# Batched double prefix sum for the first three matrices, with a reworked last-group path and merged constants

A Trainium2 kernel in Tile, reviewed for correctness before it was run.

## The reference

~~~python
import numpy as np
def setup_inputs():
    B, H, W = 4, 4224, 4224
    return {"x": np.random.randn(B, H, W).astype(np.float32)}
def reference(x):
    B, H, W = x.shape
    ps = np.cumsum(np.cumsum(x, axis=1), axis=2)
    N = min(H, W)
    diag = np.diagonal(ps, axis1=1, axis2=2)
    return np.cumsum(diag, axis=1).astype(np.float32)
import numpy as _np_drawn
_drawn = setup_inputs
def setup_inputs():
    _np_drawn.random.seed(240568524)
    return _drawn()
~~~

## The kernel before

This version passed the check below.

~~~python
from contextlib import ExitStack
import concourse.bass as bass
import concourse.tile as tile
from concourse import bass_utils, mybir
from concourse._compat import with_exitstack
FP32 = mybir.dt.float32
BF16 = mybir.dt.bfloat16
I32 = mybir.dt.int32
AX = mybir.AxisListType
ALU = mybir.AluOpType
ACT = mybir.ActivationFunctionType
@with_exitstack
def kernel_body(
    ctx: ExitStack,
    tc: tile.TileContext,
    x: bass.AP,
    out: bass.AP,
):
    nc = tc.nc
    B, H, W = x.shape
    N = H
    P = 128
    F = 3
    F2 = 2 * F
    GW = P * F
    NG = N // GW
    LB = B - 1
    LG = NG - 1
    T0 = LG * GW
    TB = N - P
    NBUF = 3
    NS = NG // 2
    consts = ctx.enter_context(tc.tile_pool(name="consts", bufs=1))
    strips = ctx.enter_context(tc.tile_pool(name="strips", bufs=NBUF))
    mup = ctx.enter_context(tc.tile_pool(name="mup", bufs=1))
    dumpool = ctx.enter_context(tc.tile_pool(name="dump", bufs=1))
    smalls = ctx.enter_context(tc.tile_pool(name="smalls", bufs=2))
    last = ctx.enter_context(tc.tile_pool(name="last", bufs=1))
    psum_d = ctx.enter_context(
        tc.tile_pool(name="psum_d", bufs=2, space=bass.MemoryType.PSUM)
    )
    psum_s = ctx.enter_context(
        tc.tile_pool(name="psum_s", bufs=1, space=bass.MemoryType.PSUM)
    )
    ctx.enter_context(tc.manual_schedule())
    HC = 528
    src_a = x[LB, T0:TB, :].rearrange("(h p) w -> p h w", p=P)
    head = last.tile([P, 2, HC], FP32, name="head")
    nc.sync.dma_start(out=head, in_=src_a[:, :, N - HC : N])
    def strip_tile():
        return strips.tile([P, F2, N], BF16, name="strip")
    def load_rows(o, b, r0):
        f = o.shape[1]
        nc.gpsimd.dma_start(
            out=o, in_=x[b, r0 : r0 + f * P, :].rearrange("(p f) w -> p f w", f=f)
        )
    prefetched = []
    for i in range(NBUF):
        t = strip_tile()
        load_rows(t, 0, i * F2 * P)
        prefetched.append(t)
    sel = consts.tile([P, 2 * NG - 1], BF16, name="sel")
    nc.vector.memset(sel, 0.0)
    nc.vector.memset(sel[:, NG - 1 : NG], 1.0)
    def upper_mask(f):
        um = consts.tile([P, f, f * P], BF16, name=f"um{f}")
        nc.vector.memset(um, 1.0)
        nc.gpsimd.affine_select(
            out=um,
            in_=um,
            compare_op=ALU.is_gt,
            fill=0.0,
            base=0,
            pattern=[[-1, f], [1, f * P]],
            channel_multiplier=-f,
        )
        return um
    um6 = upper_mask(F2)
    um3 = upper_mask(F)
    um1 = consts.tile([P, GW], BF16, name="um1")
    nc.vector.memset(um1, 1.0)
    nc.gpsimd.affine_select(
        out=um1,
        in_=um1,
        compare_op=ALU.is_gt,
        fill=0.0,
        base=0,
        pattern=[[1, GW]],
        channel_multiplier=-1,
    )
    ident = consts.tile([P, P], FP32, name="ident")
    nc.vector.memset(ident, 1.0)
    nc.gpsimd.affine_select(
        out=ident,
        in_=ident,
        compare_op=ALU.is_equal,
        fill=0.0,
        base=0,
        pattern=[[-1, P]],
        channel_multiplier=1,
    )
    HP = P // 2
    halves = consts.tile([P, HP], FP32, name="halves")
    nc.vector.tensor_add(out=halves, in0=ident[:, :HP], in1=ident[:, HP:])
    ones_row = consts.tile([NG, GW], FP32, name="ones_row")
    nc.vector.memset(ones_row, 1.0)
    def counted(name, rows, width, pieces):
        ti = consts.tile([P, GW], I32, name="counted")[:rows, :width]
        for c0, c1, base, step, cm in pieces:
            nc.gpsimd.iota(
                ti[:, c0:c1],
                pattern=[[step, c1 - c0]],
                base=base,
                channel_multiplier=cm,
            )
        tf = consts.tile([rows, width], FP32, name=name)
        nc.gpsimd.tensor_copy(out=tf, in_=ti)
        return tf
    to_end = counted("to_end", NG, GW, [(0, GW, GW, -1, 0)])
    def between_groups(name, turned):
        t0 = 1 if turned else 0
        earlier = consts.tile([NG, NG], FP32, name="earlier" + name)
        nc.gpsimd.memset(earlier, 1.0)
        pieces = [(t0, NG, -GW * (1 - t0), GW, -GW)]
        if turned:
            pieces.append((0, 1, GW * LG, GW, -GW))
        apart = counted("apart" + name, NG, NG, pieces)
        for t in (earlier, apart):
            nc.gpsimd.affine_select(
                out=t[:, t0:NG],
                in_=t[:, t0:NG],
                compare_op=ALU.is_gt,
                fill=0.0,
                base=t0,
                pattern=[[1, NG - t0]],
                channel_multiplier=-1,
            )
            if turned:
                nc.gpsimd.memset(t[0:1, :], 0.0)
        return earlier, apart
    order_whole = between_groups("_w", False)
    order_last = between_groups("_l", True)
    weights = counted("weights", P, GW, [(0, GW, 1, 1, -1)])
    nc.gpsimd.affine_select(
        out=weights,
        in_=weights,
        compare_op=ALU.is_ge,
        fill=0.0,
        base=0,
        pattern=[[1, GW]],
        channel_multiplier=-1,
    )
    R = P // 4
    steps = consts.tile([P, P], I32, name="steps")
    nc.gpsimd.iota(steps, pattern=[[4, P]], base=7, channel_multiplier=-1)
    nc.vector.tensor_single_scalar(
        out=steps, in_=steps, scalar=2, op=ALU.arith_shift_right
    )
    weights4 = consts.tile([P, P], FP32, name="weights4")
    nc.vector.tensor_scalar_max(out=weights4, in0=steps, scalar1=0.0)
    ident_h = consts.tile([P, P], BF16, name="ident_h")
    nc.vector.tensor_copy(out=ident_h, in_=ident)
    def matmul(o, lhsT, rhs, start=False):
        nc.tensor.matmul(
            o, lhsT=lhsT, rhs=rhs, start=start, stop=False, skip_group_check=True
        )
    weights4_h = consts.tile([P, P], BF16, name="weights4_h")
    nc.vector.tensor_copy(out=weights4_h, in_=weights4)
    ones_col = consts.tile([P, 1], FP32, name="ones_col")
    nc.vector.memset(ones_col, 1.0)
    def fold_in(o, src, c0, c1, w, start=False):
        for c in range(c0, c1, w):
            matmul(o, ident_h, src[..., c : c + w], start=start and c == c0)
    def act_sum(acc, src):
        w = src.shape[-1]
        dump = dumpool.tile([P, 2176], BF16, name="dump")
        nc.scalar.activation(
            out=dump[:, :w], in_=src, func=ACT.Copy, accum_out=acc
        )
    def row_sums(acc, src):
        nc.vector.reduce_sum(out=acc, in_=src, axis=AX.X)
    pairs = []
    def pair_sum(acc, src):
        w = src.shape[-1] // 2
        pair = last.tile([P, 288], FP32, name=f"pair{len(pairs)}")
        pairs.append(pair)
        nc.vector.scalar_tensor_tensor(
            out=pair[:, :w],
            in0=src[:, :w],
            scalar=1.0,
            in1=src[:, w:],
            op0=ALU.mult,
            op1=ALU.add,
            accum_out=acc,
        )
    def masked(o, i, m, acc):
        nc.vector.scalar_tensor_tensor(
            out=o,
            in0=i,
            scalar=1.0,
            in1=m,
            op0=ALU.mult,
            op1=ALU.mult,
            accum_out=acc,
        )
    def scalar_cols(r0):
        return r0 * 9 // 16 // 32 * 32
    rows6, rows3 = [], []
    for i in range(2):
        rows6.append(consts.tile([P, NG + 1, F2], FP32, name=f"rows6_{i}"))
        rows3.append(consts.tile([P, NG, F], FP32, name=f"rows3_{i}"))
        nc.vector.memset(rows6[i], 0.0)
        nc.vector.memset(rows3[i], 0.0)
    asum = last.tile([P, 2, 5], FP32, name="asum")
    dtot = last.tile([P, 1], FP32, name="dtot")
    hs = last.tile([P, 3], FP32, name="hs")
    hu = last.tile([P, 3], FP32, name="hu")
    hmu = last.tile([P, 3, GW], BF16, name="hmu")
    row_sums(hs[:, 0:2], head)
    for h in range(2):
        w = GW - h * P
        masked(hmu[:, h, :w], head[:, h, HC - w : HC], um1[:, :w], hu[:, h : h + 1])
    nc.vector.tensor_sub(out=asum[:, :, 0], in0=hs[:, 0:2], in1=hu[:, 0:2])
    for b in range(B):
        whole = b < LB
        t0 = 0 if whole else 1
        r6, r3 = rows6[b % 2], rows3[b % 2]
        d = psum_d.tile([NG, GW], FP32, name="d")
        first = [True]
        if not whole:
            nc.vector.memset(r6, 0.0)
            nc.vector.memset(r3, 0.0)
        def row_of(j):
            return (j + t0) % NG
        def columns(j, lo, hi, rhs):
            k = row_of(j)
            matmul(
                d[:, lo:hi], sel[:, NG - 1 - k : 2 * NG - 1 - k], rhs, start=first[0]
            )
            first[0] = False
        def add_up(strip, f, r0, acc, um, wp=0, ws=None):
            nw = f * P // GW
            g = r0 // GW
            hi = r0 + f * P
            for j in range(g + nw, NG):
                for q in range(f):
                    columns(j, 0, GW, strip[:, q, j * GW : (j + 1) * GW])
            if ws is None:
                ws = scalar_cols(r0)
            mu = mup.tile([P, f, f * P], BF16, name=f"mu{f}")
            block = strip[:, :, r0:hi]
            nc.vector.tensor_mul(out=mu, in0=block, in1=um)
            nc.vector.tensor_sub(out=block, in0=block, in1=mu)
            for q in range(f):
                for h in range(nw):
                    columns(g + h, 0, GW, mu[:, q, h * GW : (h + 1) * GW])
                if ws > wp:
                    act_sum(acc[:, q, 0:1], strip[:, q, wp:ws])
            row_sums(acc[:, :, 1], strip[:, :, ws:hi])
        acc6 = smalls.tile([P, NS, F2, 2], FP32, name="acc6")
        acc3 = smalls.tile([P, 2, F, 2], FP32, name="acc3")
        nc.vector.memset(acc6[:, 0, :, 0], 0.0)
        def sum_up(acc):
            nc.vector.tensor_add(
                out=acc[..., 1], in0=acc[..., 1], in1=acc[..., 0]
            )
        ns = NS if whole else NS - 1
        for s in range(ns):
            strip = prefetched.pop(0) if prefetched else None
            if strip is None:
                strip = strip_tile()
                load_rows(strip, b, s * F2 * P)
            add_up(strip, F2, s * F2 * P, acc6[:, s], um6)
            if not whole and s == 0:
                diag_b = last.tile([P, P], BF16, name="diag_b")
                nc.gpsimd.dma_start(out=diag_b, in_=x[b, TB:N, TB:N])
            if not whole and s == 1:
                row_sums(hs[:, 2:3], diag_b)
                masked(hmu[:, 2, :P], diag_b, um1[:, :P], hu[:, 2:3])
                nc.vector.tensor_sub(out=dtot, in0=hs[:, 2:3], in1=hu[:, 2:3])
                for h in range(3):
                    columns(LG, h * P, GW, hmu[:, h, : GW - h * P])
        a6 = acc6[:, :ns]
        sum_up(a6)
        for h in range(2):
            ps = slice(h * HP, (h + 1) * HP)
            k = row_of(h)
            nc.vector.tensor_copy(
                out=r6[ps, k : k + 2 * ns : 2, :], in_=a6[ps, :, :, 1]
            )
        strip = strip_tile()
        if whole:
            load_rows(strip[:, :F], b, T0)
            add_up(strip[:, :F], F, T0, acc3[:, 0], um3)
            sum_up(acc3[:, 0])
            nc.vector.tensor_copy(out=r3[:, LG, :], in_=acc3[:, 0, :, 1])
        else:
            for h in range(2):
                load_rows(strip[:, h * F : h * F + F], b, T0 - (2 - h) * GW)
            add_up(strip[:, :F], F, T0 - 2 * GW, acc3[:, 0], um3)
            sum_up(acc3[:, 0])
            nc.vector.tensor_copy(out=r3[:, row_of(LG - 2), :], in_=acc3[:, 0, :, 1])
            fold_g = psum_s.tile([P, F, 160], FP32, name="fold")
            wp, ws = 1280, 1280 + 1536
            fold_in(fold_g, strip[:, F:], 0, wp, 160, start=True)
            parts = last.tile([P, F, 3], FP32, name="parts")
            add_up(strip[:, F:], F, T0 - GW, parts, um3, wp, ws)
            row_sums(parts[:, :, 2], fold_g)
            row_sums(r3[:, row_of(LG - 1), :], parts)
        for q in range(F2):
            matmul(d[:, q : GW : F2], r6[:, :NG, q], halves)
        for q in range(F):
            matmul(d[:, q : GW : F], r3[:, :, q], ident)
        if not whole:
            strip = strip_tile()
            part_a = strip[:, 0:2]
            part_b = strip[:, 2, :TB].rearrange("p (s c) -> p s c", s=4)
            acuts = [(1536, N - HC), (0, 1536)]
            for c0, c1 in acuts:
                nc.gpsimd.dma_start(out=part_a[:, :, c0:c1], in_=src_a[:, :, c0:c1])
            CB = TB // 4
            bcut = 768
            for sb, c0, c1 in (
                (0, 0, CB),
                (1, 0, CB),
                (2, 0, CB),
                (3, 0, bcut),
                (3, bcut, CB),
            ):
                r0 = TB + sb * R
                nc.gpsimd.dma_start(
                    out=part_b[:, sb, c0:c1],
                    in_=x[b, r0 : r0 + R, :TB].rearrange("r (k c) -> r k c", k=4)[
                        :, :, c0:c1
                    ],
                )
            fold_a = psum_s.tile([P, 2, 256], FP32, name="fold_a")
            c0, c1 = acuts[0]
            cp, ca = c0 + 768, c0 + 768 + 1152
            fold_in(fold_a, part_a, c0, cp, 256, start=True)
            for h in range(2):
                act_sum(asum[:, h, 1:2], part_a[:, h, cp:ca])
            row_sums(asum[:, :, 2], part_a[:, :, ca:c1])
        pu = smalls.tile([NG, 2], FP32, name="pu")
        c12 = smalls.tile([NG, 2, GW], FP32, name="c12")
        row_sums(pu[:, 0:1], d)
        masked(c12[:, 1, :], d, to_end, pu[:, 1:2])
        earlier, apart = order_whole if whole else order_last
        carry_ps = psum_s.tile([NG, 2], FP32, name="carry_ps")
        matmul(carry_ps, earlier, pu, start=True)
        matmul(carry_ps[:, 1:2], apart, pu[:, 0:1])
        carry = smalls.tile([NG, 2], FP32, name="carry")
        nc.vector.tensor_copy(out=carry, in_=carry_ps)
        for i, src in enumerate((d, c12[:, 0, :])):
            nc.vector.tensor_tensor_scan(
                out=c12[:, i, :],
                data0=ones_row,
                data1=src,
                initial=carry[:, i : i + 1],
                op0=ALU.mult,
                op1=ALU.add,
            )
        j1 = NG - t0
        nc.sync.dma_start(
            out=out[b, : j1 * GW].rearrange("(g i) -> g i", i=GW),
            in_=c12[t0:NG, 1, :],
        )
        if whole:
            continue
        c0, c1 = acuts[1]
        cp = c0 + 768
        fold_in(fold_a, part_a, c0, cp, 256)
        for h in range(2):
            act_sum(asum[:, h, 3:4], part_a[:, h, cp:c1])
        row_sums(asum[:, :, 4], fold_a)
        arows = last.tile([P, 2], FP32, name="arows")
        row_sums(arows, asum)
        M0 = 2 * P
        E0 = GW - R
        fin = psum_s.tile([1, GW], FP32, name="fin")
        fin_e = psum_s.tile([1, R], FP32, name="fin_e")
        yl = last.tile([1, GW], FP32, name="yl")
        def weigh(rows, w, r0, start=False):
            matmul(fin[:, r0:], rows, w[:, : GW - r0], start=start)
        def finish(c0, c1):
            nc.vector.tensor_add(
                out=yl[:, c0:c1], in0=fin[:, c0:c1], in1=c12[0:1, 1, c0:c1]
            )
        by_ps = psum_s.tile([P, P], FP32, name="fold")
        for c in range(0, CB, P):
            matmul(by_ps, part_b[:, 0, c : c + P], weights4_h, start=c == 0)
        by = last.tile([P, P], FP32, name="by")
        nc.scalar.copy(out=by, in_=by_ps)
        weigh(dtot, weights, M0, start=True)
        weigh(ones_col, by, M0)
        weigh(arows[:, 0:1], weights, 0)
        weigh(arows[:, 1:2], weights, P)
        bsum = last.tile([P, 2, 2], FP32, name="bsum")
        for k, ca in ((0, 512), (1, 448)):
            act_sum(bsum[:, k, 0:1], part_b[:, k + 1, :ca])
            pair_sum(bsum[:, k, 1:2], part_b[:, k + 1, ca:])
        finish(0, M0)
        for k in range(2):
            for i in (1, 0):
                weigh(bsum[:, k, i : i + 1], weights4, M0 + (k + 1) * R)
        esum = last.tile([P, 3], FP32, name="esum")
        act_sum(esum[:, 0:1], part_b[:, 3, :320])
        pair_sum(esum[:, 1:2], part_b[:, 3, 320:bcut])
        pair_sum(esum[:, 2:3], part_b[:, 3, bcut:])
        for k in (1, 0, 2):
            matmul(fin_e, esum[:, k : k + 1], weights4[:, :R], start=k == 1)
        finish(M0, GW)
        nc.sync.dma_start(
            out=out[b, T0 : T0 + E0].unsqueeze(0), in_=yl[:, :E0]
        )
        ye = last.tile([1, R], FP32, name="ye")
        nc.vector.tensor_add(out=ye, in0=fin_e, in1=yl[:, E0:])
        nc.sync.dma_start(out=out[b, T0 + E0 : N].unsqueeze(0), in_=ye)
_INS = ['x']
_OUTS = [((4, 4224), 'float32')]
def kernel(**inputs):
    import numpy as _np
    import concourse.bacc as _bacc
    import concourse.tile as _tile
    from concourse import mybir as _mybir
    from concourse.bass_utils import run_bass_kernel_spmd as _run
    nc = _bacc.Bacc("TRN2", target_bir_lowering=False, num_devices=1)
    arrays, args = {}, []
    for name in _INS:
        a = _np.ascontiguousarray(inputs[name])
        if a.dtype.kind in "iu":
            a = a.astype(_np.int64)
        arrays[f"in_{name}_dram"] = a
        args.append(nc.dram_tensor(f"in_{name}_dram", a.shape, _mybir.dt.from_np(a.dtype), kind="ExternalInput").ap())
    for i, (shape, dtype) in enumerate(_OUTS):
        dt = _mybir.dt.from_np(_np.dtype(dtype))
        args.append(nc.dram_tensor(f"out_{i}_dram", shape, dt, kind="ExternalOutput").ap())
    with _tile.TileContext(nc) as tc:
        kernel_body(tc, *args)
    r = _run(nc, [arrays], core_ids=[0])
    got = tuple(r.results[0][f"out_{i}_dram"] for i in range(len(_OUTS)))
    return got[0]
~~~

## The change

The kernel forms the doubly accumulated diagonal of the 2-D prefix sum by collecting, for each index, the entries whose larger coordinate equals it, and then scanning twice. This version gathers the first three matrices into one 33-row PSUM accumulator, so that the carry matmuls, both scans and the store run once for all three instead of once per matrix. For the last matrix it loads the whole 384-wide corner block in fp32 at the start, limits the streamed tail to 3840 columns, and splits the final accumulator into two banks so that one part can be finished early. Constants that share a fill value are merged into common tiles to save memsets.

~~~diff
--- before.py
+++ after.py
@@ -29,25 +29,28 @@
     T0 = LG * GW
     TB = N - P
     NBUF = 3
     NS = NG // 2
+    NW = NG * LB
     consts = ctx.enter_context(tc.tile_pool(name="consts", bufs=1))
     strips = ctx.enter_context(tc.tile_pool(name="strips", bufs=NBUF))
     mup = ctx.enter_context(tc.tile_pool(name="mup", bufs=1))
     dumpool = ctx.enter_context(tc.tile_pool(name="dump", bufs=1))
     smalls = ctx.enter_context(tc.tile_pool(name="smalls", bufs=2))
     last = ctx.enter_context(tc.tile_pool(name="last", bufs=1))
     psum_d = ctx.enter_context(
-        tc.tile_pool(name="psum_d", bufs=2, space=bass.MemoryType.PSUM)
+        tc.tile_pool(name="psum_d", bufs=1, space=bass.MemoryType.PSUM)
     )
     psum_s = ctx.enter_context(
         tc.tile_pool(name="psum_s", bufs=1, space=bass.MemoryType.PSUM)
     )
     ctx.enter_context(tc.manual_schedule())
-    HC = 528
-    src_a = x[LB, T0:TB, :].rearrange("(h p) w -> p h w", p=P)
-    head = last.tile([P, 2, HC], FP32, name="head")
-    nc.sync.dma_start(out=head, in_=src_a[:, :, N - HC : N])
+    HC = GW
+    NH = N - HC
+    src = x[LB, T0:N, :].rearrange("(h p) w -> p h w", p=P)
+    src_a = src[:, 0:2, :]
+    head = last.tile([P, F, HC], FP32, name="head")
+    nc.sync.dma_start(out=head, in_=src[:, :, NH:N])
     def strip_tile():
         return strips.tile([P, F2, N], BF16, name="strip")
     def load_rows(o, b, r0):
         f = o.shape[1]
@@ -58,14 +61,15 @@
     for i in range(NBUF):
         t = strip_tile()
         load_rows(t, 0, i * F2 * P)
         prefetched.append(t)
-    sel = consts.tile([P, 2 * NG - 1], BF16, name="sel")
+    sel = consts.tile([P, 2 * NW - 1], BF16, name="sel")
     nc.vector.memset(sel, 0.0)
-    nc.vector.memset(sel[:, NG - 1 : NG], 1.0)
-    def upper_mask(f):
-        um = consts.tile([P, f, f * P], BF16, name=f"um{f}")
-        nc.vector.memset(um, 1.0)
+    nc.vector.memset(sel[:, NW - 1 : NW], 1.0)
+    um_all = consts.tile([P, (F2 * F2 + F * F + F) * P], BF16, name="um")
+    nc.vector.memset(um_all, 1.0)
+    def upper_mask(f, c0):
+        um = um_all[:, c0 : c0 + f * f * P].rearrange("p (q c) -> p q c", q=f)
         nc.gpsimd.affine_select(
             out=um,
             in_=um,
             compare_op=ALU.is_gt,
@@ -74,12 +78,11 @@
             pattern=[[-1, f], [1, f * P]],
             channel_multiplier=-f,
         )
         return um
-    um6 = upper_mask(F2)
-    um3 = upper_mask(F)
-    um1 = consts.tile([P, GW], BF16, name="um1")
-    nc.vector.memset(um1, 1.0)
+    um6 = upper_mask(F2, 0)
+    um3 = upper_mask(F, F2 * F2 * P)
+    um1 = um_all[:, (F2 * F2 + F * F) * P :]
     nc.gpsimd.affine_select(
         out=um1,
         in_=um1,
         compare_op=ALU.is_gt,
@@ -87,10 +90,13 @@
         base=0,
         pattern=[[1, GW]],
         channel_multiplier=-1,
     )
-    ident = consts.tile([P, P], FP32, name="ident")
-    nc.vector.memset(ident, 1.0)
+    ones_all = consts.tile([P, P + 1 + GW], FP32, name="ones_all")
+    nc.vector.memset(ones_all, 1.0)
+    ident = ones_all[:, :P]
+    ones_col = ones_all[:, P : P + 1]
+    ones_row = ones_all[:NW, P + 1 :]
     nc.gpsimd.affine_select(
         out=ident,
         in_=ident,
         compare_op=ALU.is_equal,
@@ -100,11 +106,9 @@
         channel_multiplier=1,
     )
     HP = P // 2
     halves = consts.tile([P, HP], FP32, name="halves")
-    nc.vector.tensor_add(out=halves, in0=ident[:, :HP], in1=ident[:, HP:])
-    ones_row = consts.tile([NG, GW], FP32, name="ones_row")
-    nc.vector.memset(ones_row, 1.0)
+    nc.gpsimd.tensor_add(out=halves, in0=ident[:, :HP], in1=ident[:, HP:])
     def counted(name, rows, width, pieces):
         ti = consts.tile([P, GW], I32, name="counted")[:rows, :width]
         for c0, c1, base, step, cm in pieces:
             nc.gpsimd.iota(
@@ -115,32 +119,44 @@
             )
         tf = consts.tile([rows, width], FP32, name=name)
         nc.gpsimd.tensor_copy(out=tf, in_=ti)
         return tf
-    to_end = counted("to_end", NG, GW, [(0, GW, GW, -1, 0)])
-    def between_groups(name, turned):
+    to_end = counted("to_end", NW, GW, [(0, GW, GW, -1, 0)])
+    def between_groups(name, n, turned):
         t0 = 1 if turned else 0
-        earlier = consts.tile([NG, NG], FP32, name="earlier" + name)
+        rows = n * NG
+        earlier = consts.tile([rows, rows], FP32, name="earlier" + name)
         nc.gpsimd.memset(earlier, 1.0)
-        pieces = [(t0, NG, -GW * (1 - t0), GW, -GW)]
+        pieces = [(t0, rows, -GW * (1 - t0), GW, -GW)]
         if turned:
             pieces.append((0, 1, GW * LG, GW, -GW))
-        apart = counted("apart" + name, NG, NG, pieces)
+        apart = counted("apart" + name, rows, rows, pieces)
         for t in (earlier, apart):
             nc.gpsimd.affine_select(
-                out=t[:, t0:NG],
-                in_=t[:, t0:NG],
+                out=t[:, t0:],
+                in_=t[:, t0:],
                 compare_op=ALU.is_gt,
                 fill=0.0,
                 base=t0,
-                pattern=[[1, NG - t0]],
+                pattern=[[1, rows - t0]],
                 channel_multiplier=-1,
             )
+            if n > 1:
+                tb = t.rearrange("k (b m) -> k b m", b=n)
+                nc.gpsimd.affine_select(
+                    out=tb,
+                    in_=tb,
+                    compare_op=ALU.is_ge,
+                    fill=0.0,
+                    base=0,
+                    pattern=[[-NG, n], [0, NG]],
+                    channel_multiplier=1,
+                )
             if turned:
                 nc.gpsimd.memset(t[0:1, :], 0.0)
         return earlier, apart
-    order_whole = between_groups("_w", False)
-    order_last = between_groups("_l", True)
+    order_whole = between_groups("_w", LB, False)
+    order_last = between_groups("_l", 1, True)
     weights = counted("weights", P, GW, [(0, GW, 1, 1, -1)])
     nc.gpsimd.affine_select(
         out=weights,
         in_=weights,
@@ -165,10 +181,8 @@
             o, lhsT=lhsT, rhs=rhs, start=start, stop=False, skip_group_check=True
         )
     weights4_h = consts.tile([P, P], BF16, name="weights4_h")
     nc.vector.tensor_copy(out=weights4_h, in_=weights4)
-    ones_col = consts.tile([P, 1], FP32, name="ones_col")
-    nc.vector.memset(ones_col, 1.0)
     def fold_in(o, src, c0, c1, w, start=False):
         for c in range(c0, c1, w):
             matmul(o, ident_h, src[..., c : c + w], start=start and c == c0)
     def act_sum(acc, src):
@@ -205,39 +219,37 @@
         )
     def scalar_cols(r0):
         return r0 * 9 // 16 // 32 * 32
     rows6, rows3 = [], []
-    for i in range(2):
-        rows6.append(consts.tile([P, NG + 1, F2], FP32, name=f"rows6_{i}"))
-        rows3.append(consts.tile([P, NG, F], FP32, name=f"rows3_{i}"))
+    for i, n in enumerate((NW, NG)):
+        rows6.append(consts.tile([P, n + 1, F2], FP32, name=f"rows6_{i}"))
+        rows3.append(consts.tile([P, n, F], FP32, name=f"rows3_{i}"))
         nc.vector.memset(rows6[i], 0.0)
         nc.vector.memset(rows3[i], 0.0)
-    asum = last.tile([P, 2, 5], FP32, name="asum")
-    dtot = last.tile([P, 1], FP32, name="dtot")
+    asum = last.tile([P, 2, 4], FP32, name="asum")
+    dtot = last.tile([P, F], FP32, name="dtot")
     hs = last.tile([P, 3], FP32, name="hs")
     hu = last.tile([P, 3], FP32, name="hu")
     hmu = last.tile([P, 3, GW], BF16, name="hmu")
-    row_sums(hs[:, 0:2], head)
-    for h in range(2):
+    row_sums(hs, head)
+    for h in range(F):
         w = GW - h * P
-        masked(hmu[:, h, :w], head[:, h, HC - w : HC], um1[:, :w], hu[:, h : h + 1])
-    nc.vector.tensor_sub(out=asum[:, :, 0], in0=hs[:, 0:2], in1=hu[:, 0:2])
+        masked(hmu[:, h, :w], head[:, h, HC - w :], um1[:, :w], hu[:, h : h + 1])
+    nc.vector.tensor_sub(out=dtot, in0=hs, in1=hu)
+    nc.gpsimd.tensor_copy(out=asum[:, :, 0], in_=dtot[:, 0:2])
     for b in range(B):
         whole = b < LB
-        t0 = 0 if whole else 1
-        r6, r3 = rows6[b % 2], rows3[b % 2]
-        d = psum_d.tile([NG, GW], FP32, name="d")
-        first = [True]
-        if not whole:
-            nc.vector.memset(r6, 0.0)
-            nc.vector.memset(r3, 0.0)
+        r6, r3 = rows6[b // LB], rows3[b // LB]
+        if b in (0, LB):
+            rows = NG if b else NW
+            d = psum_d.tile([rows, GW], FP32, name=f"d{rows}")
+            first = [True]
         def row_of(j):
-            return (j + t0) % NG
+            return b * NG + j if whole else (j + 1) % NG
         def columns(j, lo, hi, rhs):
             k = row_of(j)
-            matmul(
-                d[:, lo:hi], sel[:, NG - 1 - k : 2 * NG - 1 - k], rhs, start=first[0]
-            )
+            lhsT = sel[:, NW - 1 - k : NW - 1 - k + rows]
+            matmul(d[:, lo:hi], lhsT, rhs, start=first[0])
             first[0] = False
         def add_up(strip, f, r0, acc, um, wp=0, ws=None):
             nw = f * P // GW
             g = r0 // GW
@@ -259,68 +271,57 @@
             row_sums(acc[:, :, 1], strip[:, :, ws:hi])
         acc6 = smalls.tile([P, NS, F2, 2], FP32, name="acc6")
         acc3 = smalls.tile([P, 2, F, 2], FP32, name="acc3")
         nc.vector.memset(acc6[:, 0, :, 0], 0.0)
-        def sum_up(acc):
-            nc.vector.tensor_add(
-                out=acc[..., 1], in0=acc[..., 1], in1=acc[..., 0]
-            )
+        def sum_up(o, acc):
+            nc.vector.tensor_add(out=o, in0=acc[..., 0], in1=acc[..., 1])
         ns = NS if whole else NS - 1
         for s in range(ns):
             strip = prefetched.pop(0) if prefetched else None
             if strip is None:
                 strip = strip_tile()
                 load_rows(strip, b, s * F2 * P)
             add_up(strip, F2, s * F2 * P, acc6[:, s], um6)
-            if not whole and s == 0:
-                diag_b = last.tile([P, P], BF16, name="diag_b")
-                nc.gpsimd.dma_start(out=diag_b, in_=x[b, TB:N, TB:N])
             if not whole and s == 1:
-                row_sums(hs[:, 2:3], diag_b)
-                masked(hmu[:, 2, :P], diag_b, um1[:, :P], hu[:, 2:3])
-                nc.vector.tensor_sub(out=dtot, in0=hs[:, 2:3], in1=hu[:, 2:3])
-                for h in range(3):
+                for h in range(F):
                     columns(LG, h * P, GW, hmu[:, h, : GW - h * P])
         a6 = acc6[:, :ns]
-        sum_up(a6)
         for h in range(2):
             ps = slice(h * HP, (h + 1) * HP)
             k = row_of(h)
-            nc.vector.tensor_copy(
-                out=r6[ps, k : k + 2 * ns : 2, :], in_=a6[ps, :, :, 1]
-            )
+            sum_up(r6[ps, k : k + 2 * ns : 2, :], a6[ps])
         strip = strip_tile()
         if whole:
             load_rows(strip[:, :F], b, T0)
             add_up(strip[:, :F], F, T0, acc3[:, 0], um3)
-            sum_up(acc3[:, 0])
-            nc.vector.tensor_copy(out=r3[:, LG, :], in_=acc3[:, 0, :, 1])
+            sum_up(r3[:, row_of(LG), :], acc3[:, 0])
         else:
             for h in range(2):
                 load_rows(strip[:, h * F : h * F + F], b, T0 - (2 - h) * GW)
             add_up(strip[:, :F], F, T0 - 2 * GW, acc3[:, 0], um3)
-            sum_up(acc3[:, 0])
-            nc.vector.tensor_copy(out=r3[:, row_of(LG - 2), :], in_=acc3[:, 0, :, 1])
+            sum_up(r3[:, row_of(LG - 2), :], acc3[:, 0])
             fold_g = psum_s.tile([P, F, 160], FP32, name="fold")
             wp, ws = 1280, 1280 + 1536
             fold_in(fold_g, strip[:, F:], 0, wp, 160, start=True)
             parts = last.tile([P, F, 3], FP32, name="parts")
             add_up(strip[:, F:], F, T0 - GW, parts, um3, wp, ws)
             row_sums(parts[:, :, 2], fold_g)
             row_sums(r3[:, row_of(LG - 1), :], parts)
+        if b < LB - 1:
+            continue
         for q in range(F2):
-            matmul(d[:, q : GW : F2], r6[:, :NG, q], halves)
+            matmul(d[:, q : GW : F2], r6[:, :rows, q], halves)
         for q in range(F):
             matmul(d[:, q : GW : F], r3[:, :, q], ident)
         if not whole:
             strip = strip_tile()
             part_a = strip[:, 0:2]
-            part_b = strip[:, 2, :TB].rearrange("p (s c) -> p s c", s=4)
-            acuts = [(1536, N - HC), (0, 1536)]
+            part_b = strip[:, 2, :NH].rearrange("p (s c) -> p s c", s=4)
+            acuts = [(1536, NH), (0, 1536)]
             for c0, c1 in acuts:
                 nc.gpsimd.dma_start(out=part_a[:, :, c0:c1], in_=src_a[:, :, c0:c1])
-            CB = TB // 4
-            bcut = 768
+            CB = NH // 4
+            bcut = CB - 256
             for sb, c0, c1 in (
                 (0, 0, CB),
                 (1, 0, CB),
                 (2, 0, CB),
@@ -329,88 +330,93 @@
             ):
                 r0 = TB + sb * R
                 nc.gpsimd.dma_start(
                     out=part_b[:, sb, c0:c1],
-                    in_=x[b, r0 : r0 + R, :TB].rearrange("r (k c) -> r k c", k=4)[
+                    in_=x[b, r0 : r0 + R, :NH].rearrange("r (k c) -> r k c", k=4)[
                         :, :, c0:c1
                     ],
                 )
             fold_a = psum_s.tile([P, 2, 256], FP32, name="fold_a")
             c0, c1 = acuts[0]
-            cp, ca = c0 + 768, c0 + 768 + 1152
-            fold_in(fold_a, part_a, c0, cp, 256, start=True)
+            cp, ca = c0 + 1792, c0 + 1792 + 256
+            fold_in(fold_a, part_a, c0, c0 + 1280, 256, start=True)
             for h in range(2):
                 act_sum(asum[:, h, 1:2], part_a[:, h, cp:ca])
             row_sums(asum[:, :, 2], part_a[:, :, ca:c1])
-        pu = smalls.tile([NG, 2], FP32, name="pu")
-        c12 = smalls.tile([NG, 2, GW], FP32, name="c12")
+        pu = last.tile([rows, 2], FP32, name=f"pu{rows}")
+        c12 = last.tile([rows, 2, GW], FP32, name=f"c12{rows}")
         row_sums(pu[:, 0:1], d)
-        masked(c12[:, 1, :], d, to_end, pu[:, 1:2])
+        masked(c12[:, 1, :], d, to_end[:rows], pu[:, 1:2])
         earlier, apart = order_whole if whole else order_last
-        carry_ps = psum_s.tile([NG, 2], FP32, name="carry_ps")
+        carry_ps = psum_s.tile([NW, 2], FP32, name="carry_ps")[:rows]
         matmul(carry_ps, earlier, pu, start=True)
         matmul(carry_ps[:, 1:2], apart, pu[:, 0:1])
-        carry = smalls.tile([NG, 2], FP32, name="carry")
+        if not whole:
+            fold_in(fold_a, part_a, c0 + 1280, cp, 256)
+        carry = last.tile([rows, 2], FP32, name=f"carry{rows}")
         nc.vector.tensor_copy(out=carry, in_=carry_ps)
         for i, src in enumerate((d, c12[:, 0, :])):
             nc.vector.tensor_tensor_scan(
                 out=c12[:, i, :],
-                data0=ones_row,
+                data0=ones_row[:rows],
                 data1=src,
                 initial=carry[:, i : i + 1],
                 op0=ALU.mult,
                 op1=ALU.add,
             )
-        j1 = NG - t0
+        if whole:
+            to = out[0:LB, :].rearrange("b (g i) -> (b g) i", i=GW)
+            nc.sync.dma_start(out=to, in_=c12[:, 1, :])
+            continue
         nc.sync.dma_start(
-            out=out[b, : j1 * GW].rearrange("(g i) -> g i", i=GW),
-            in_=c12[t0:NG, 1, :],
-        )
-        if whole:
-            continue
-        c0, c1 = acuts[1]
-        cp = c0 + 768
-        fold_in(fold_a, part_a, c0, cp, 256)
-        for h in range(2):
-            act_sum(asum[:, h, 3:4], part_a[:, h, cp:c1])
-        row_sums(asum[:, :, 4], fold_a)
+            out=out[b, :T0].rearrange("(g i) -> g i", i=GW), in_=c12[1:, 1, :]
+        )
+        fold_in(fold_a, part_a, *acuts[1], 256)
+        row_sums(asum[:, :, 3], fold_a)
         arows = last.tile([P, 2], FP32, name="arows")
         row_sums(arows, asum)
         M0 = 2 * P
         E0 = GW - R
-        fin = psum_s.tile([1, GW], FP32, name="fin")
+        fin_a = psum_s.tile([1, M0], FP32, name="fin_a")
+        fin_b = psum_s.tile([1, P], FP32, name="fin_b")
         fin_e = psum_s.tile([1, R], FP32, name="fin_e")
         yl = last.tile([1, GW], FP32, name="yl")
-        def weigh(rows, w, r0, start=False):
-            matmul(fin[:, r0:], rows, w[:, : GW - r0], start=start)
-        def finish(c0, c1):
+        def weigh_a(rows, r0, start=False):
+            matmul(fin_a[:, r0:], rows, weights[:, : M0 - r0], start=start)
+        def weigh_b(rows, w, r0, start=False):
+            lo = max(r0, M0)
+            matmul(fin_b[:, lo - M0 :], rows, w[:, lo - r0 : GW - r0], start=start)
+        def finish(src, c0, c1):
             nc.vector.tensor_add(
-                out=yl[:, c0:c1], in0=fin[:, c0:c1], in1=c12[0:1, 1, c0:c1]
+                out=yl[:, c0:c1], in0=src, in1=c12[0:1, 1, c0:c1]
             )
         by_ps = psum_s.tile([P, P], FP32, name="fold")
         for c in range(0, CB, P):
-            matmul(by_ps, part_b[:, 0, c : c + P], weights4_h, start=c == 0)
+            w = min(P, CB - c)
+            matmul(by_ps[:w], part_b[:, 0, c : c + w], weights4_h, start=c == 0)
         by = last.tile([P, P], FP32, name="by")
         nc.scalar.copy(out=by, in_=by_ps)
-        weigh(dtot, weights, M0, start=True)
-        weigh(ones_col, by, M0)
-        weigh(arows[:, 0:1], weights, 0)
-        weigh(arows[:, 1:2], weights, P)
+        weigh_b(dtot[:, 2:3], weights, M0, start=True)
+        for h in range(2):
+            weigh_a(arows[:, h : h + 1], h * P, start=h == 0)
+        weigh_b(ones_col, by, M0)
+        for h in range(2):
+            weigh_b(arows[:, h : h + 1], weights, h * P)
         bsum = last.tile([P, 2, 2], FP32, name="bsum")
-        for k, ca in ((0, 512), (1, 448)):
+        for k, ca in ((0, 480), (1, 416)):
             act_sum(bsum[:, k, 0:1], part_b[:, k + 1, :ca])
             pair_sum(bsum[:, k, 1:2], part_b[:, k + 1, ca:])
-        finish(0, M0)
+        finish(fin_a, 0, M0)
         for k in range(2):
             for i in (1, 0):
-                weigh(bsum[:, k, i : i + 1], weights4, M0 + (k + 1) * R)
+                weigh_b(bsum[:, k, i : i + 1], weights4, M0 + (k + 1) * R)
         esum = last.tile([P, 3], FP32, name="esum")
-        act_sum(esum[:, 0:1], part_b[:, 3, :320])
-        pair_sum(esum[:, 1:2], part_b[:, 3, 320:bcut])
+        act_sum(esum[:, 0:1], part_b[:, 3, :288])
+        pair_sum(esum[:, 1:2], part_b[:, 3, 288:bcut])
         pair_sum(esum[:, 2:3], part_b[:, 3, bcut:])
         for k in (1, 0, 2):
             matmul(fin_e, esum[:, k : k + 1], weights4[:, :R], start=k == 1)
-        finish(M0, GW)
+        finish(fin_b, M0, GW)
         nc.sync.dma_start(
             out=out[b, T0 : T0 + E0].unsqueeze(0), in_=yl[:, :E0]
         )
         ye = last.tile([1, R], FP32, name="ye")
~~~

## The check

The check is the build for the chip, then a run in the instruction-level simulator with its race detector on. The run must end, and the outputs must be finite and agree with the reference within bounds. The ways it can end:

A. it passes
B. a data race: two accesses to the same memory (SBUF, PSUM or DRAM) that nothing orders, a PSUM bank conflict among them
C. a semaphore race: a wait that different increments can meet, or an increment or clear that is not ordered with a wait and can change what the wait sees
D. deadlock or hang: instructions wait on each other for ever, whether the build finds the cycle, the simulator stops, or the run times out
E. NaN or inf turns up in an output or on the way
F. wrong values: finite, but they differ from the reference by more than the check allows
G. a read of memory that was never written or still holds another tile's data, or an access out of bounds
H. the build refuses the kernel: no space, an operand or instruction that the hardware rules do not allow, or a check of the builder such as low-precision accumulation
I. the chip stops the program with an error

## The review, before the run

Constants: N=4224, NG=11, NW=33, GW=384, NH=3840, T0=3840, TB=4096.

**Space.** This deserves the least trust.
- PSUM: `d33`, `d11`, `fold`, `fold_a`, `carry_ps`, `fin_a`, `fin_b` and `fin_e` are eight tags of at most 2 KiB, one buffer each. That is exactly eight banks.
- SBUF per partition, rounded to 32 bytes:
  - `strips` 152064, `mup` 11520, `dump` 4352
  - `consts` about 23.1 KB, `smalls` 640, `last` about 20.3 KB
- The total is about 211.9 KB. The limit is about 208 KiB (224 KiB less the 16 KiB descriptor scratch, per the Trainium skill's SBUF page), so roughly 1 KB is left. The old version used about 210.7 KB. It fits, narrowly.

**Accumulator `d33`.**
- It is allocated only for `b in (0, LB)`, and `first` is reset there. The first matmul is `columns(2, 0, GW, …)`, which covers all 33 rows and 384 columns with start set, so every later write accumulates.
- `sel[:, NW - 1 - k : NW - 1 - k + rows]` puts the single 1 (column 32) at index k. The slice ends at 65-k, within 65 columns; with rows=11 it also stays inside.
- `row_of` gives b*11+j for whole matrices, so the batches use disjoint rows of `rows6[0]` and `rows3[0]`. Both were zeroed once, so no second memset is needed.
- `r6[ps, k : k + 2 * ns : 2, :]` reaches at most 23:33 of 34 rows.
- The last matrix uses index `b // LB` = 1, with its own zeroed tiles.
- At b=2 the DVE reads `d33` while PE moves on to `d11`, which is another bank.

**Carries.**
- `apart` is 384(m-k-1). The first select keeps k<m.
- The added select keeps k-11·batch(m)≥0. Together they leave only earlier groups of the same matrix.
- The turned [11,11] form works out as before.
- `to_end[:rows]`, `ones_row[:rows]` and `carry_ps[:rows]` all start at partition 0 with matching shapes.
- The merged store `"b (g i) -> (b g) i"` is legal because 4224 = 11·384.

**Last group, coverage.**
- `head` is rows 3840..4223 by columns 3840..4223. `hs - hu` is the lower part including the diagonal for all three row blocks.
- `part_a` columns:
  - 1536..2816 folded first
  - 2816..3328 folded after the carry matmuls, while `c0` is still 1536
  - 3328..3584 on ScalarE, 3584..3840 on VectorE
  - 0..1536 folded last
- Each column is counted once, and `asum` fills all four of its slots.
- `part_b` has CB=960. The five loads cover all of it, with bcut=704.
- Pair widths are 240, 272, 208 and 128, within 288.
- `by_ps` takes seven 128-wide chunks and one of 64. The full-width start comes first, so the 64-row add lands on written cells.

**Final weights.**
- `fin_a` starts with 256 columns. `fin_b` starts with the `dtot[:, 2:3]` matmul over 128 columns.
- `weigh_b` slices are 256:384 and 128:256 for the two `arows`, and 0:96 and 0:64 for `bsum`, each matching its output width.
- `finish(fin_a, …)` reads a different bank from later `fin_b` writes.

**Ordering.**
- Tile generates the waits. `asum[:, :, 0]` on GpSimd waits for `dtot`, which needs only the head DMA and masks queued earlier, so there is no cycle.
- `halves` on GpSimd stays within each core's own partitions.
- Masks sharing `um_all` are disjoint column ranges. `ones_all` is memset before the `ident` select.
- Strip slot use is the same as in the passing version.
- Rebinding `src` in the scan loop is harmless, because `src_a` is already built.

**Uninitialised reads.** `acc6[:, 0, :, 0]` is still zeroed. `hmu` is read only over the widths that were written.

**Numerics.** The corner's third block is now read in fp32 instead of bf16; the rest is unchanged.

Chances: A 86, B 2, C 1, D 2, E 1, F 3, G 1, H 4, I 0.

Forecast: A

## The result

The version passed the check. It also gave the right result on a Trainium2 chip.

## Why

**Three matrices in one accumulator.** `if b in (0, LB):` allocates `d` and resets `first` together, at b=0 and b=3 only. The first write is a full-width `columns` call with start set. Its stationary slice `sel[:, NW - 1 - k : NW - 1 - k + rows]` has 33 columns, so the write touches all 33 rows and all 384 columns. Later matmuls add. Had the reset stayed once per matrix, the start at b=1 would have overwritten all 33 rows of `d`, losing matrix 0's sums so far. Had the slice kept the old `NG - 1 - k : 2 * NG - 1 - k`, then for k up to 10 it would have held 11 columns, not 33, and missed the 1 in column 32.

**Rows stay apart.** `return b * NG + j if whole else (j + 1) % NG` gives the first three matrices rows 0..10, 11..21 and 22..32. `rows6[0]` and `rows3[0]` are filled over three trips and read once, after `if b < LB - 1:` lets b=2 through. They are zeroed once, and each trip writes only its own rows. The last matrix has its own tiles through `b // LB`, so the two memsets that were removed are not missed. The old index `b % 2` would have put matrix 1 in the 11-row tile and stopped the batching from working.

**Carries stop at matrix borders.** In `between_groups` the first select keeps m > k. The select under `if n > 1:` keeps k >= 11·(m // 11). Both apply to `earlier` and to `apart`, whose entries are 384(m-k-1). Without the second select, matrices 1 and 2 would start from the sums of the matrices before them, giving finite but wrong values.

**The last block of 384.** `head` now holds rows and columns 3840..4223 in fp32. The streamed parts stop at column 3840. `part_a` is cut at 0, 1536, 2816, 3328, 3584 and 3840. Folds take 1536..2816, 2816..3328 and 0..1536, ScalarE takes 3328..3584, and VectorE the rest. Nothing is counted twice. The second fold sits after the carry matmuls and still uses `c0` = 1536, because `c0, c1 = acuts[0]` is the last assignment in that scope. The four slots of `asum` are all written before `row_sums(arows, asum)`.

**The ragged chunk.** CB is 960, which is seven chunks of 128 and one of 64. `w = min(P, CB - c)` with `by_ps[:w]` handles the last. The first chunk covers 128 partitions with start, so the last adds to written cells. With the old fixed width, the last slice would have run past column 960 of its section.

**Two final banks.** `fin_a` opens at 256 columns and `fin_b` at 128, each with its own start. In one bank the second start would have cleared the written-bits of the first. `lo = max(r0, M0)` makes the weight slices 256:384 and 128:256 for the two `arows`.

**Space.** The PSUM tags come to eight one-bank tiles. SBUF comes to 211904 bytes a partition by hand count, against about 212,800 once the descriptor scratch is taken off. By that count about 900 bytes are left.

**Not settled.** The margin between the error and the bound is not printed. The true allocation figures are not printed either, so the space margin rests on the count. None of the slips above was tried: not run. Ordering between engines is Tile's work, and the clean race detector run is the evidence for it.

## On a chip

A simulator pass leaves open how the chip's PSUM written-bits behave: the Trainium skill's PSUM page says that they survive from earlier kernels and act per 32-partition quadrant and column. The code meets this by opening each accumulator with a start matmul over its full extent, and this version did give the right result on a Trainium2 chip; how many runs that covers is not shown.

## The review in hindsight

The forecast was right. The steps that decided it were the row count in `d33` with its single start, the two selects that confine the carries, the column-by-column coverage of the last block, and the tally of eight PSUM banks and about 211.9 KB of SBUF.

One statement was wrong. The review says "The corner's third block is now read in fp32 instead of bf16; the rest is unchanged." `HC` fell from 528 to 384, so for the first two row blocks columns 3696..3839 moved the other way, from the fp32 `head` to the bf16 `part_a`. The old and new values of `HC` show it. The result did not turn on it, since most of the data already goes through bf16 strips.

"Strip slot use is the same" was stated without a count. It holds: each matrix still takes six strips, five plus one for the first three, and four plus two for the last.

## What to carry to other kernels

When per-matrix work is batched into one accumulator, check that the start flag and the zeroing move to once per batch, that each member has its own rows, and that any carry matrix is cut at member borders as well as being triangular. When a region's border moves, list every cut over the new range, give each column one owner, and recheck loops whose chunk width no longer divides the range. When an accumulator is split into two parts that are open at once, a start in each calls for separate banks or separate quadrants, because a start clears the written-bits of its whole bank over the quadrants written.
